# A change to a kernel

A Trainium2 kernel in raw Bass. Each change is traced through the code before it is run; then its result is given, and at the end why.

## The inputs

From the reference program:

~~~python
D_MODEL = 1024
BATCH = 1
SEQ = 512
DEPTH = 2
N_MEM = 256
A_HEADS = 8
A_HEAD_DIM = 64
A_WIDTH = A_HEADS * A_HEAD_DIM
KV_RANK = 128
IDX_HEADS = 8
IDX_DIM = 32
TOPK_MAX = 256
Q_BLOCK = 128
POOL_WINDOWS = (2, 4, 8, 16)
N_POOL_GROUPS = 4
POOL_GROUP = 64
POOL_WIDTH = N_POOL_GROUPS * POOL_GROUP
C_HEADS = 4
C_HEAD_DIM = 64
C_WIDTH = C_HEADS * C_HEAD_DIM
N_BRANCH = 3
REL_BUCKETS = 32
REL_MAX_DIST = 128
D_FF = 2816
EPS = 1e-6
NEG = -1e30
IN_SPLITS = (A_WIDTH, KV_RANK, IDX_HEADS * IDX_DIM, IDX_DIM, IDX_HEADS,
             POOL_WIDTH, C_WIDTH, N_BRANCH * D_MODEL)
IN_WIDTH = sum(IN_SPLITS)
kernel_name = "hybrid_dsa_pool_memattn_macaron"
_drawn_inputs = setup_inputs
def setup_inputs(seed: int = 0) -> dict:
    key = jax.random.key(seed)
    ks = jax.random.split(key, 24)
    f32 = jnp.float32
    L = DEPTH
    def nrm(k, shape, fan_in):
        return jax.random.normal(k, shape, f32) * fan_in ** -0.5
    def gain(k, shape):
        return 1.0 + 0.05 * jax.random.normal(k, shape, f32)
    return {
        "x": jax.random.normal(ks[0], (BATCH, SEQ, D_MODEL), f32),
        "mem": jax.random.normal(ks[1], (BATCH, N_MEM, D_MODEL), f32),
        "rel_bias": 0.5 * jax.random.normal(ks[2], (REL_BUCKETS, A_HEADS), f32),
        "ffn1_norm": gain(ks[3], (L, D_MODEL)),
        "ffn1_w_in": nrm(ks[4], (L, D_MODEL, 2 * D_FF), D_MODEL),
        "ffn1_w_out": nrm(ks[5], (L, D_FF, D_MODEL), D_FF),
        "mix_norm": gain(ks[6], (L, D_MODEL)),
        "w_in": nrm(ks[7], (L, D_MODEL, IN_WIDTH), D_MODEL),
        "kv_norm": gain(ks[8], (L, KV_RANK)),
        "w_uk": nrm(ks[9], (L, KV_RANK, A_HEADS, A_HEAD_DIM), KV_RANK),
        "w_uv": nrm(ks[10], (L, KV_RANK, A_HEADS, A_HEAD_DIM), KV_RANK),
        "w_pool": nrm(ks[11], (L, N_POOL_GROUPS, POOL_GROUP, POOL_GROUP), POOL_GROUP),
        "pool_scale": gain(ks[12], (L, POOL_WIDTH)),
        "mem_norm": gain(ks[13], (L, D_MODEL)),
        "w_mem_kv": nrm(ks[14], (L, D_MODEL, 2 * C_WIDTH), D_MODEL),
        "w_branch_a": nrm(ks[15], (L, A_WIDTH, D_MODEL), A_WIDTH),
        "w_branch_b": nrm(ks[16], (L, POOL_WIDTH, D_MODEL), POOL_WIDTH),
        "w_branch_c": nrm(ks[17], (L, C_WIDTH, D_MODEL), C_WIDTH),
        "w_out": nrm(ks[18], (L, D_MODEL, D_MODEL), D_MODEL),
        "ffn2_norm": gain(ks[19], (L, D_MODEL)),
        "ffn2_w_in": nrm(ks[20], (L, D_MODEL, 2 * D_FF), D_MODEL),
        "ffn2_w_out": nrm(ks[21], (L, D_FF, D_MODEL), D_FF),
        "final_norm": gain(ks[22], (D_MODEL,)),
    }
def setup_inputs(seed=0):
    import zlib
    import numpy as np
    out = dict(_drawn_inputs(seed))
    spreads = {}
    factors = {'kv_norm': 4.947, 'mem_norm': 8.0}
    for name, (base, spread) in spreads.items():
        noise = np.random.default_rng([zlib.crc32(name.encode()), seed]).standard_normal(out[name].shape)
        drawn = base * np.exp(spread * noise) if base else spread * noise
        out[name] = __import__('jax').numpy.asarray(drawn.astype(out[name].dtype))
    for name, factor in factors.items():
        out[name] = (out[name] * factor).astype(out[name].dtype)
    return out
~~~

## The kernel

This version passes the check below. Parts that the changes do not touch are left out, as marked.

~~~python
import math
from collections import namedtuple
from contextlib import ExitStack
import numpy as np
import concourse.bass as bass
from concourse import mybir
F32 = mybir.dt.float32
F32R = mybir.dt.float32r
ALU = mybir.AluOpType
ACT = mybir.ActivationFunctionType
AX = mybir.AxisListType
P = 128
D = 1024
T = 512
L = 2
M = 256
KD = D // P
QB = T // P
H = 8
# ... lines 20 to 35 left out
RAW_SLOTS, SPLIT_SLOTS, BANKS = 2, 4, 4
TH = T // 2
# ... lines 38 to 41 left out
def lay_pairs():
# ... lines 43 to 47 left out
    for pos, (kind, group, at) in enumerate(order):
# ... lines 49 to 52 left out
        unit += 2 * int(kind == "S")
    return flow, count["S"], count["7"], hid, unit
FLOW, N_S, N_K, N_HID, OUT_UNIT = lay_pairs()
OUT_CHUNK = OUT_UNIT
U_FFN = C_FFN = OUT_UNIT + KD
N_GROUP = {"A": 0, "B": 1}
assert N_K % 2 == 0 and U_FFN % 4 == 0
def pair_of(kind, group, at):
# ... lines 61 to 70 stand in the diff
SUMS_AT = {-1: (0,), 1: (1,), 2: (2, 3)}
SUMS_AT_LAUNCH = {1: (0, 1), 2: (2, 3)}
U_MEM, C_MEM = U_FFN, C_FFN
U_IN, C_IN = U_MEM + 4, C_MEM + 4
# ... lines 75 to 77 left out
U_WO, C_WO = U_BA + KD, C_BA + KD
# ... lines 79 to 108 left out
PAIRED = (2, 3)
STEPS = attention_steps()
SOFTMAX = [i for i, s in enumerate(STEPS) if s[0] in "AC"]
# ... lines 112 to 120 left out
    kind, i = slot
# ... lines 122 to 134 left out
    plan, at, scored = {}, 0, 0
    for s in slots:
        kind, i = s
# ... lines 138 to 164 left out
        for _, kind, n, _ in PLAN[slot]:
# ... lines 166 to 175 left out
S_INDEX = {u: n for n, u in enumerate(S_USES)}
# ... lines 177 to 207 left out
def trunk(nc, xT, memT, wA, wO, wC, wM, wR, par, const, hot, out, bias_once, bias_rows):
    ctx = ExitStack()
    with ctx:
        def sb(name, shape, dt=F32, scope=ctx):
            return scope.enter_context(nc.sbuf_tensor(name, shape, dt))
        def sem(name):
            return ctx.enter_context(nc.semaphore(name))
# ... lines 215 to 224 left out
        with ExitStack() as unrounded:
            wS = sb("wS", [P, SPLIT_SLOTS * 8 * P], F32, unrounded)
# ... lines 227 to 232 left out
        rms = sb("rms", [P, T])
        ssq = sb("ssq", [P, T])
        ta = sb("ta", [P, T])
# ... lines 236 to 238 left out
        sg = sb("sg", [P, 2, T])
# ... lines 240 to 244 left out
        with ExitStack() as ffn:
# ... lines 246 to 251 left out
            with ExitStack() as unrounded:
                sumS = sb("sumS", [P, KD, T], F32, unrounded)
            sumL = sb("sumL", [P, KD, T], F32R, ffn)
            with ExitStack() as within:
                keep = sb("keep", [P, 2, T], F32, within)
            ssqH, ssqL = sb("ssqH", [P, T], F32R, ffn), sb("ssqL", [P, T], F32R, ffn)
            mem_rms = sb("mem_rms", [P, M], F32, ffn)
        mem_piece = keep[:, :, :].rearrange("p a (b m) -> p (a b) m", m=M)
# ... lines 260 to 330 left out
        wH_flat, wL_flat = (t[:, :, :].rearrange("p s n -> p (s n)") for t in (wH, wL))
        def half_slot(t, n):
            return t[:, n * 4 * P:(n + 1) * 4 * P]
        def quarter(name):
            at = ("A11", "A12", "A21", "A22").index(name)
            return raw[:, at // 2, (at % 2) * 4 * P:(at % 2) * 4 * P + 4 * P]
        def weights_at(name, g):
            if name == "S3":
                return 4 if g % 2 == 0 else 7
            return {"A11": 0, "A12": 1, "S2": 2, "S1": 3, "A22": 5, "S4": 6}[name]
# ... lines 341 to 346 left out
        def ffn_at(l, f):
            return l * 2 + f
        def sums_at(l, f):
            return SUMS_AT if l or f else SUMS_AT_LAUNCH
        def k_at(l, f, p):
            return ffn_at(l, f) * N_K + p.n
        def s_at(l, f, p):
            return ffn_at(l, f) * N_S + p.n
        def hid_at(l, f, p):
            return ffn_at(l, f) * N_HID + p.hid
        def last_k(l, f):
            return ffn_at(l, f) * N_K + N_K - 1
        def hidden_row(p):
            if p.group == "C":
                hi, lo, n = (earlyH, earlyL, p.at) if p.at < 2 else (far4H, far4L, p.at - 2)
                return hi[:, n, :], lo[:, n, :]
# ... lines 363 to 372 stand in the diff
        def gain(at, k):
            return pr[:, bass.ds(at + k, 1)]
        bank = [ctx.enter_context(nc.psum_tensor(f"bank{i}", [P, 512], F32)) for i in range(BANKS - 2)]
        banks_two = ctx.enter_context(nc.psum_tensor("banks_two", [P, 2, 512], F32))
        bank += [banks_two[:, i, :] for i in range(2)]
        sbank = [ctx.enter_context(nc.psum_tensor(f"sbank{i}", [P, 512], F32)) for i in range(2)]
        tbank = ctx.enter_context(nc.psum_tensor("tbank", [P, 512], F32))
        obank = ctx.enter_context(nc.psum_tensor("obank", [P, 512], F32))
# ... lines 381 to 395 left out
        evacuated = sem("evacuated")
        quarter_landed = {n: sem("quarter_" + n) for n in ("A11", "A21", "A22", "A12")}
        pool_sum = sem("pool_sum")
        a22_copied = sem("a22_copied")
        vector_sum = sem("vector_sum")
        k_rounded = sem("k_rounded")
        late_rounded = sem("late_rounded")
        pool_low = sem("pool_low")
        vector_low = sem("vector_low")
        late_low = sem("late_low")
        product_done = sem("product_done")
        first_copied = sem("first_copied")
        mixed = sem("mixed")
        mixed_two = sem("mixed_two")
        crossed = sem("crossed")
        k_scaled = sem("k_scaled")
        k_sigmoid = sem("k_sigmoid")
# ... lines 413 to 418 stand in the diff
        mem_piece_landed = sem("mem_piece_landed")
        sum_row = sem("sum_row")
        token_sum = sem("token_sum")
# ... lines 422 to 425 left out
        gated = sem("gated")
        hidden_high = sem("hidden_high")
# ... lines 428 to 443 left out
        mem_squared = sem("mem_squared")
        mem_ssq = sem("mem_ssq")
        mem_normed = sem("mem_normed")
# ... lines 447 to 497 left out
        def slot_used(eng, l, f, p, name):
# ... lines 499 to 503 left out
            else:
                before = g - 2 if name == "S3" else g - 1
# ... lines 506 to 511 left out
        class Steps:
            def __init__(self, eng, s):
                self.eng, self.s, self.n = eng, s, 0
            def done(self, ins):
                self.n += 1
                ins.then_inc(self.s, 1)
# ... lines 518 to 526 left out
        def _(sp):
# ... lines 528 to 548 left out
            def layer(l):
# ... lines 550 to 557 left out
                def quarters_free(q, g):
                    if q == "A11":
                        sp.wait_ge(pool_low, pool_lows_to(g, "A11"))
                    elif q == "A12":
                        sp.wait_ge(pool_low, pool_lows_to(g, "A12"))
                        sp.wait_ge(vector_sum, 2 * g + 2)
                    elif q == "A21":
                        sp.wait_ge(pool_sum, 2 * g + 2)
                    else:
                        sp.wait_ge(pool_sum, 2 * g + 2)
                        sp.wait_ge(a22_copied, g + 1)
                def load_seven(f, p, src):
                    g = k_at(l, f, p)
                    for q in ("A11", "A12", "A21", "A22"):
                        s, half = int(q[1]) - 1, int(q[2]) - 1
                        if p.run == 0:
                            sp.wait_ge(split_done, l * UNITS + u_first[f] + p.unit - 2 + s + 1 + RAW_SLOTS)
                        else:
                            quarters_free(q, g - 1)
                        sp.dma_start(quarter(q), src(s)[:, half * 4 * P:half * 4 * P + 4 * P]
                                     ).then_inc(quarter_landed[q], 16)
                def load_mem_piece(group):
                    last = pair_of("K", group, 7)
# ... lines 581 to 586 stand in the diff
                    for p in FLOW:
                        if p.kind == "S":
                            for s in range(2):
                                if p.unit + s < RAW_SLOTS and f == 0:
                                    continue
                                sp.wait_ge(split_done, l * UNITS + unit + p.unit + s + 1)
                                sp.dma_start(raw[:, s, :], wA[l * 88 + 44 * f + 2 * p.at + s, :, :]
                                             ).then_inc(raw_landed[s], 16)
                        elif p.kind == "K":
                            if f == 0 and (p.group, p.at) == ("C", 4):
                                sp.wait_ge(product_done, 7 * k_at(l, f, pair_of("O", "B", 3)) + 7)
                                sp.dma_start(mem[:, :, :], memT).then_inc(mem_loaded, 16)
                            n = l * 88 + 44 * f + 2 * (GROUPS[p.group][0] + p.at)
                            load_seven(f, p, lambda s: wA[n + s, :, :])
                        else:
                            if f == 0 and (p.group, p.at) == ("A", 0):
                                sp.wait_ge(token_ready, 4 * ffn_at(l, f) + 4)
                                sp.dma_start(pr[:, :], par[l, :, :]).then_inc(par_loaded, 16)
# ... lines 605 to 613 left out
                with sp.Fori(0, 2) as j:
                    for i in range(12):
# ... lines 616 to 618 left out
                        if kind < 2:
                            src = wM[bass.ds(l * 48 + j * 8 + (24 + 2 * f + kind), 1), :, :]
                        else:
                            src = wR[bass.ds(l * 16 + j * 4 + f, 1), :, :]
# ... lines 623 to 637 left out
        def _(pool):
# ... lines 639 to 669 left out
            for l in range(L):
# ... lines 671 to 675 left out
                def k_weights(f, p):
                    g = k_at(l, f, p)
                    def low(name):
# ... lines 679 to 683 left out
                        pool.tensor_tensor(half_slot(wL_flat, n), full, half_slot(wH_flat, n).bitcast(F32),
                                           ALU.subtract).then_inc(pool_low, 1)
# ... lines 686 to 688 left out
                    pool.tensor_tensor(half_slot(wS, weights_at("S3", g)), quarter("A11"), quarter("A21"),
                                       ALU.subtract).then_inc(pool_sum, 1)
                    low("A11")
                    low("A12")
                    pool.wait_ge(quarter_landed["A22"], 16 * (g + 1))
                    slot_used(pool, l, f, p, "S1")
                    pool.tensor_tensor(half_slot(wS, weights_at("S1", g)), quarter("A21"), quarter("A22"),
                                       ALU.add).then_inc(pool_sum, 1)
                    low("S3")
                    low("S1")
                def couple_lows(f, p):
                    c, j = couple_at(ffn_at(l, f), p), p.at % 4
                    for i, r in enumerate((2 * j + 1, 2 * j)):
                        pool.wait_ge(couple_sum, 3 * c + 3)
# ... lines 703 to 708 stand in the diff
                            split_piece(l, nth, s, half)
                    for p in FLOW:
                        if p.kind == "S":
                            for u in (p.unit, p.unit + 1):
                                if f == 0 and u < FIRST_PIECES:
                                    continue
                                split(l, (u_first[f] + u) // RAW_SLOTS, l * UNITS + u_first[f] + u, u % SPLIT_SLOTS,
# ... lines 716 to 724 stand in the diff
                        split(l, (first + s) // RAW_SLOTS, l * UNITS + first + s, s, N_OUT * P)
                    units(first, KD, N_OUT * P, skip=1)
                ffn_units(0)
# ... lines 728 to 736 left out
            for k in LAST_BY_POOL:
                pool.tensor_tensor(gate_a[:, k, :], h[:, k, :], rms[:, :], ALU.mult).then_inc(out_ready_pool, 1)
        @block.tensor
        def _(pe):
# ... lines 741 to 809 left out
            for l in range(L):
                def ffn(f, u_from, ssq_count, norm_n):
# ... lines 812 to 821 left out
                    def standard(p):
# ... lines 823 to 829 left out
                        for i in range(2):
# ... lines 831 to 845 left out
                            exact(dst[:, :], u % SPLIT_SLOTS, [(k, k) for k in range(KD)], u0H, u0L,
                                  before=weights).then_inc(unit_used, 1)
# ... lines 848 to 850 left out
                    def product(dst, g, name, token, begin=False, end=False):
                        n = weights_at(name, g)
                        for k in range(4):
                            cols = slice((4 * n + k) * P, (4 * n + k) * P + P)
                            a, b = wH_flat[:, cols], wL_flat[:, cols]
                            hi, lo = token(k)
# ... lines 857 to 876 left out
                    def seven_products(p):
# ... lines 878 to 881 left out
                        if p.kind == "O" and p.at == 0:
                            pe.wait_ge(pair_done, k_at(l, f, pair_of("K", p.group, 7)) + 1)
# ... lines 884 to 887 left out
                        if p.run == 0:
                            pe.wait_ge(token_ready, 4 * ffn_at(l, f) + 4)
                        pe.wait_ge(vector_low, g + 1)
                        product(bank[1][:, high], g, "S2", lambda k: sum_of(p, k, 2), end=True)
                        bank_free(p, 3)
                        pe.wait_ge(pool_low, pool_lows_to(g, "S1"))
# ... lines 894 to 899 stand in the diff
                        product(bank[2][:, high], g, "S4", lambda k: row(p, 4 + k, 1), end=True)
                    def outs():
                        u, c = l * UNITS + unit + OUT_UNIT, l * CHUNKS + chunk + OUT_CHUNK
                        def rows(i, ks):
                            for k in ks:
                                p = pair_of("K", "C", k)
                                if i < 2:
                                    pe.wait_ge(pair_done, k_at(l, f, p) + 1)
                                w = i % SPLIT_SLOTS
                                a, b = wH[:, w, k * P:(k + 1) * P], wL[:, w, k * P:(k + 1) * P]
                                hi, lo = hidden_row(p)
# ... lines 911 to 1169 left out
                for f in range(KD):
# ... lines 1171 to 1176 left out
                    exact(bank[(C_WO + f) % BANKS][:, :], (U_WO + f) % SPLIT_SLOTS, [(k, k) for k in range(KD)],
                          u1H, u1L, before=ready).then_inc(unit_used, 1)
# ... lines 1179 to 1185 left out
        def _(act):
# ... lines 1187 to 1220 left out
            act.activation(bias_table, tbank[0:H, 0:NBIAS], ACT.Copy).then_inc(bias_copied, 1)
            act.wait_ge(bias_copied, 1)
            act.dma_start(bias_once, bias_table).then_inc(bias_stored, 16)
            for l in range(L):
                def ffn(f, root_n):
# ... lines 1226 to 1228 left out
                    def sums_of_tokens(j):
# ... lines 1230 to 1235 left out
                        act.activation(tbank[:, :], h[:, j, :], ACT.Copy, scale=at[0][:, at[1] + j:at[1] + j + 1]
                                       ).then_inc(sum_row, 1)
                        for i in range(2):
                            act.wait_ge(token_sum, 2 * n + (i + 1))
                            act.activation(u1H[:, 2 * j + i, :], sbank[i][:, :], ACT.Copy).then_inc(token_high, 1)
# ... lines 1241 to 1249 stand in the diff
                        act.wait_ge(pool_sum, 2 * g + (1 if name == "S3" else 2))
                        act.activation(half_slot(wH_flat, n), half_slot(wS, n), ACT.Copy).then_inc(k_rounded, 1)
                    def round_quarter(p, name):
                        g = k_at(l, f, p)
                        act.wait_ge(quarter_landed[name], 16 * (g + 1))
                        slot_used(act, l, f, p, name)
                        act.activation(half_slot(wH_flat, weights_at(name, g)), quarter(name), ACT.Copy
                                       ).then_inc(k_rounded, 1)
                    def round_s2(p):
                        g = k_at(l, f, p)
                        act.wait_ge(vector_sum, 2 * g + 2)
                        slot_used(act, l, f, p, "S2")
                        act.activation(half_slot(wH_flat, weights_at("S2", g)), sbank[0][:, :], ACT.Copy
                                       ).then_inc(k_rounded, 1)
                    def round_late(p, name):
                        g = k_at(l, f, p)
# ... lines 1266 to 1273 stand in the diff
                            act.activation(sg[:, 0, :], ta[:, :], ACT.Sigmoid).then_inc(k_sigmoid, 1)
                        else:
                            act.wait_ge(scaled, s_at(l, f, p) + 1)
# ... lines 1277 to 1286 stand in the diff
                        else:
                            act.wait_ge(gated, s_at(l, f, p) + 1)
                            act.activation(hi, src[:, 0:hi.shape[-1]], ACT.Copy).then_inc(hidden_high, 1)
                    def couple_highs(p):
                        c, j = couple_at(ffn_at(l, f), p), p.at % 4
                        for i, r in enumerate((2 * j + 1, 2 * j)):
                            act.wait_ge(couple_sum, 3 * c + 2 + i)
                            act.activation(sumH[:, r, :], sumS[:, r, :], ACT.Copy).then_inc(couple_high, 1)
                    def square_mem(p):
                        act.wait_ge(mem_piece_landed, l * 32 + 16 * N_GROUP[p.group] + 16)
                        act.activation(mem_piece[:, p.at, :], mem_piece[:, p.at, :], ACT.Square).then_inc(mem_squared, 1)
                    def window(last, now, then):
                        seven_then = then is not None and then.kind != "S"
                        seven_now = now is not None and now.kind != "S"
                        if seven_now:
                            round_late(now, "A22")
                        if seven_then:
                            round_quarter(then, "A11")
                        if last is not None and last.kind == "K":
                            sigmoid(last)
                        if seven_now:
# ... lines 1308 to 1327 stand in the diff
                        pairs = [None] + FLOW + [None]
                        for last, now, then in zip(pairs, pairs[1:-1], pairs[2:]):
                            window(last, now, then)
                            for j in sums_at(l, f).get(now.pos, ()):
# ... lines 1332 to 1369 left out
                def exps(i):
# ... lines 1371 to 1374 left out
                    src = sbank[n % 2]
# ... lines 1376 to 1514 left out
                for k in range(KD):
                    src = bank[(C_WO + k) % BANKS][:, :]
# ... lines 1517 to 1545 left out
        def _(dve):
# ... lines 1547 to 1591 left out
            for l in range(L):
                def ffn(f, norm_n):
# ... lines 1594 to 1596 left out
                    def sums_of_tokens(j):
                        n = 4 * ffn_at(l, f) + j
                        at = (cst, K_GAIN) if f == 0 and l == 0 else (pr, G_NEXT if f == 0 else G_FFN2)
                        near, far = (at[0][:, at[1] + k:at[1] + k + 1] for k in (j, 4 + j))
# ... lines 1601 to 1609 left out
                        dve.scalar_tensor_tensor(sbank[0][:, TH:T], h[:, 4 + j, 0:TH], far, sbank[1][:, 0:TH],
                                                 ALU.mult, ALU.subtract).then_inc(token_sum, 1)
                        dve.scalar_tensor_tensor(sbank[1][:, TH:T], h[:, 4 + j, TH:T], far, tbank[:, TH:T],
                                                 ALU.mult, ALU.subtract).then_inc(token_sum, 1)
                        for i in range(2):
                            dve.wait_ge(token_high, 2 * n + (i + 1))
                            dve.wait_ge(token_sum, 2 * n + (i + 1))
                            ins = dve.tensor_tensor(u1L[:, 2 * j + i, :], sbank[i][:, :],
                                                    u1H[:, 2 * j + i, :].bitcast(F32), ALU.subtract)
                        ins.then_inc(token_ready, 1)
                    def sum_two(p):
                        g = k_at(l, f, p)
# ... lines 1622 to 1628 stand in the diff
                        dve.wait_ge(quarter_landed["A12"], 16 * (g + 1))
                        dve.wait_ge(late_low, 2 * g)
                        dve.wait_ge(vector_sum, 2 * g + 1)
                        dve.tensor_tensor(sbank[1][:, :], quarter("A12"), sbank[0][:, :], ALU.subtract
                                          ).then_inc(vector_sum, 1)
                    def low_s2(p):
                        g = k_at(l, f, p)
                        n = weights_at("S2", g)
                        dve.wait_ge(k_rounded, rounds_to(g, "S2"))
                        dve.tensor_tensor(half_slot(wL_flat, n), sbank[0][:, :], half_slot(wH_flat, n).bitcast(F32),
                                          ALU.subtract).then_inc(vector_low, 1)
                    def low_late(p, name):
# ... lines 1641 to 1647 stand in the diff
                        dve.wait_ge(unit_used, unit_at(l, unit + p.unit))
                        dve.tensor_tensor(a, a, rms[:, :], ALU.mult).then_inc(scaled, 1)
                    def twice(t):
                        return t.unsqueeze(1).broadcast_to([P, 2, TH])
                    def halves(t):
                        return t.rearrange("p (a t) -> p a t", a=2)
# ... lines 1654 to 1667 stand in the diff
                    def finish_blocks(p):
# ... lines 1669 to 1681 stand in the diff
                        g = k_at(l, f, p)
# ... lines 1683 to 1699 stand in the diff
                            dve.wait_ge(k_scaled, n + 1)
                            own.done(dve.tensor_tensor(bank[2][:, :], bank[2][:, :], ta[:, :], ALU.mult))
                            own.wait()
                            if p.group == "C":
# ... lines 1704 to 1710 stand in the diff
                        dve.wait_ge(sigmoid_ready, n + 1)
# ... lines 1712 to 1721 stand in the diff
                        else:
# ... lines 1723 to 1750 stand in the diff
                        if last is not None:
                            if last.kind != "S":
                                finish_blocks(last)
                            if last.kind == "O":
                                add_rows(last)
                            else:
                                gate(last)
                        if seven_now:
# ... lines 1759 to 1782 stand in the diff
                        pairs = [None] + FLOW + [None]
                        for last, now, then in zip(pairs, pairs[1:-1], pairs[2:]):
                            window(last, now, then)
                            for j in sums_at(l, f).get(now.pos, ()):
# ... lines 1787 to 1797 left out
                def finish_h(k, ps, sq, scale, n, g, hi, lo):
                    row = (lambda t: t[:, k, :]) if isinstance(k, int) else (
                        lambda t: t[:, bass.ds(k, 1), :].rearrange("p a t -> p (a t)"))
                    dve.scalar_tensor_tensor(ps, ps, scale, row(h), ALU.mult, ALU.add).then_inc(h_added, 1)
# ... lines 1802 to 1826 left out
                def norm_mem():
# ... lines 1828 to 1830 left out
                    for k in range(KD):
                        ins = dve.tensor_tensor(mem[:, k, :], mem[:, k, :], mem_rms[:, :], ALU.mult)
# ... lines 1833 to 1878 left out
                def add_score(s):
# ... lines 1880 to 1883 left out
                    src = sbank[S_INDEX[("score", s, 0)] % 2]
# ... lines 1885 to 1920 left out
                def logits(i):
# ... lines 1922 to 1925 left out
                    src = sbank[n % 2]
# ... lines 1927 to 1936 left out
                    elif kind == "A":
# ... lines 1938 to 1943 left out
                        width, near = P * (a + 1), P * max(a - 1, 0)
# ... lines 1945 to 1986 left out
                def low_turned(i):
# ... lines 1988 to 1993 left out
                    if lows_to(i) == 1:
                        last = SOFTMAX.index(STEPS.index(("A", PAIRED[0] - 1, H - 1)))
# ... lines 1996 to 2012 left out
                for at in SLOTS:
# ... lines 2014 to 2019 left out
                    if kind == "in":
                        off = i if i < N_IN else N_IN + 3 * ((i - N_IN) // 2) + (i - N_IN) % 2
                        cof = i if i < N_IN else N_IN + 4 * ((i - N_IN) // 2) + (i - N_IN) % 2
                        src = bank[(C_IN + cof) % BANKS][:, :]
# ... lines 2024 to 2035 left out
                    else:
# ... lines 2037 to 2041 left out
                        last = bank[(c + 1) % BANKS][:, :]
# ... lines 2043 to 2131 left out
        at = {"q": 0, "ckv": 512, "iq": 640, "misc": 896, "z": 936, "qc": 1192, "gate": 1448}
# ... lines 2133 to 2143 left out
        after = a["ffn1_norm"][l + 1] if l + 1 < L else a["final_norm"]
# ... lines 2145 to 2168 left out
~~~

## The check

Each version is built for the chip and then run in the instruction-level simulator with its race detector on. The run must end, and the outputs must be finite and agree with the reference within bounds. A version can fail by a data race, a semaphore race, a deadlock, NaN or inf, wrong values, a read of memory that it has not written, or a refusal by the build. The simulator fills memory that was never written with NaN and refuses most reads of bytes that still belong to an earlier tile. The race detector takes semaphore waits and drains, with what follows from them, as order. Queue order serves between TensorE's matmuls and transposes, except in the row-tile case below; on another engine it does not order a compute instruction's write after an earlier compute instruction's read, whatever the distance. It also counts as data races, when nothing orders them, two engines on one PSUM bank and 32-partition quadrant, reads included; two matmuls from different row tiles of one tiling mode into one bank and quadrant; and two Pool instructions in which different Q7 cores both read or both write the same 16 partitions, the cores being counted from each operand's start partition. A wait on an engine's compute instruction covers its earlier compute instructions. Most reads of SBUF or PSUM bytes last written under another tensor's name are refused, padding included.

## Change 1, to the kernel above

~~~diff
--- before.py
+++ after.py
@@ -61,10 +61,8 @@
     return next(p for p in FLOW if p.group == group and p.at == at and (p.kind == "O") == (kind == "O"))
 def in_couple(p):
     return p.kind != "O" and p.group in "AB"
-def couples_due(now, last):
-    if now is not None and now.pos in (4, 5):
-        return [FLOW[2 * (now.pos - 4) + 1]]
-    return [last] if last is not None and last.kind == "K" and last.group in "AB" and last.at >= 4 else []
+def second_of(p):
+    return in_couple(p) and p.at >= 4
 def couple_at(ffn, p):
     return ffn * 8 + N_GROUP[p.group] * 4 + p.at % 4
 PRODUCTS = ("A11", "A12", "S2", "S1", "S3", "A22", "S4")
@@ -363,10 +361,10 @@
             if p.at < 4:
                 return near4H[:, p.at, :], near4L[:, p.at, :]
             return far4H[:, p.at - 4, :], far4L[:, p.at - 4, :]
-        def kept(p):
-            return keep[:, p.at % 2, :] if p.at >= 4 else sumS[:, 2 * p.at, :]
-        def a22_bank(g):
-            return (tbank, obank)[g % 2]
+        def made_in(p):
+            return obank if p.kind == "S" else bank[2]
+        def summed(f_at, p):
+            return 3 * couple_at(f_at, p) + (3 if p.at >= 4 else 1)
         u_first, c_first = (0, U_FFN2), (0, C_FFN2)
         def masks(qb):
             return causal if qb == 0 else picks[qb][:, :]
@@ -413,6 +411,8 @@
         k_gated = sem("k_gated")
         k_high = sem("k_high")
         pair_done = sem("pair_done")
+        cross_copied = sem("cross_copied")
+        first_kept = sem("first_kept")
         couple_sum = sem("couple_sum")
         couple_high = sem("couple_high")
         couple_low = sem("couple_low")
@@ -581,6 +581,8 @@
                     sp.wait_ge(pair_done, k_at(l, 0, last) + 1)
                     sp.wait_ge(couple_sum, 3 * couple_at(ffn_at(l, 0), last) + 3)
                     n = 4 * N_GROUP[group]
+                    if n:
+                        sp.wait_ge(mem_ssq, l * KD + n)
                     sp.dma_start(mem_piece[:, :, :], memT[:, n:n + 4, :]).then_inc(mem_piece_landed, 16)
                 def ffn_units(f):
                     unit = u_first[f]
@@ -703,6 +705,18 @@
                         pool.wait_ge(couple_high, 2 * c + i + 1)
                         pool.tensor_tensor(sumL[:, r, :], sumS[:, r, :], sumH[:, r, :].bitcast(F32), ALU.subtract
                                            ).then_inc(couple_low, 1)
+                def add_mem(p):
+                    k = 4 * N_GROUP[p.group] + p.at
+                    pool.wait_ge(mem_squared, l * KD + k + 1)
+                    if k == 0:
+                        if l:
+                            pool.wait_ge(mem_normed, l)
+                        pool.tensor_scalar(mem_rms[:, :], mem_piece[:, p.at, :], 1.0, 0.0, ALU.mult, ALU.add
+                                           ).then_inc(mem_ssq, 1)
+                        return
+                    pool.wait_ge(mem_ssq, l * KD + k)
+                    pool.tensor_tensor(mem_rms[:, :], mem_piece[:, p.at, :], mem_rms[:, :], ALU.add
+                                       ).then_inc(mem_ssq, 1)
                 def ffn_units(f):
                     if f == 0:
                         for nth, (s, half) in enumerate(PIECE_ORDER):
@@ -716,9 +730,11 @@
                                       1024)
                         else:
                             k_weights(f, p)
-                        if p.pos > 0:
-                            for q in couples_due(FLOW[p.pos - 1], FLOW[p.pos - 2] if p.pos > 1 else None):
-                                couple_lows(f, q)
+                        before = FLOW[p.pos - 2] if p.pos >= 2 else None
+                        if before is not None and second_of(before):
+                            couple_lows(f, before)
+                        if before is not None and before.kind == "O" and f == 0:
+                            add_mem(before)
                     first = u_first[f] + OUT_UNIT
                     for s in range(SPLIT_SLOTS):
                         pool.wait_ge(product_done, slots_left(last_k(l, f), s))
@@ -894,6 +910,9 @@
                         product(bank[3][:, low], g, "S1", lambda k: sum_of(p, k, 1), begin=True)
                         product(bank[3][:, high], g, "S3", lambda k: sum_of(p, k, 3), end=True)
                         bank_free(p, 2)
+                        before = FLOW[p.pos - 1]
+                        if before.kind == "K" and in_couple(before):
+                            pe.wait_ge(couple_sum, summed(ffn_at(l, f), before))
                         pe.wait_ge(late_low, 2 * g + 1)
                         product(bank[2][:, low], g, "A22", lambda k: sum_of(p, k, 4), begin=True)
                         pe.wait_ge(late_low, 2 * g + 2)
@@ -1241,9 +1260,9 @@
                     def copy_a22(p):
                         g = k_at(l, f, p)
                         act.wait_ge(quarter_landed["A22"], 16 * (g + 1))
-                        if g >= 2:
-                            act.wait_ge(late_low, 2 * (g - 2) + 1)
-                        act.activation(a22_bank(g)[:, :], quarter("A22"), ACT.Copy).then_inc(a22_copied, 1)
+                        if g:
+                            act.wait_ge(late_low, 2 * (g - 1) + 1)
+                        act.activation(tbank[:, :], quarter("A22"), ACT.Copy).then_inc(a22_copied, 1)
                     def round_sum(p, name):
                         g = k_at(l, f, p)
                         n = weights_at(name, g)
@@ -1266,8 +1285,7 @@
                         act.wait_ge(vector_sum, 2 * g + 2)
                         slot_used(act, l, f, p, name)
                         act.activation(half_slot(wH_flat, weights_at(name, g)),
-                                       (a22_bank(g) if name == "A22" else sbank[1])[:, :], ACT.Copy
-                                       ).then_inc(late_rounded, 1)
+                                       (tbank if name == "A22" else sbank[1])[:, :], ACT.Copy).then_inc(late_rounded, 1)
                     def sigmoid(p):
                         if p.kind == "K":
                             act.wait_ge(k_scaled, hid_at(l, f, p) + 1)
@@ -1277,10 +1295,15 @@
                             act.activation(sg[:, 0, :], banks_of(p)[0][:, :], ACT.Sigmoid).then_inc(sigmoid_ready, 1)
                     def copy_first(p):
                         act.wait_ge(product_done, 7 * k_at(l, f, p) + 1)
-                        act.activation(sg[:, 0, 0:TH], bank[0][:, 0:TH], ACT.Copy).then_inc(first_copied, 1)
+                        act.activation(ta[:, 0:TH], bank[0][:, 0:TH], ACT.Copy).then_inc(first_copied, 1)
+                    def copy_cross(p):
+                        act.wait_ge(mixed, k_at(l, f, p) + 1)
+                        act.activation(ta[:, TH:T], obank[:, TH:T], ACT.Copy).then_inc(cross_copied, 1)
+                    def keep_first(p):
+                        act.activation(sumS[:, 2 * p.at, :], made_in(p)[:, :], ACT.Copy).then_inc(first_kept, 1)
                     def high(p):
                         hi = hidden_row(p)[0]
-                        src = bank[2] if p.group == "C" else kept(p)
+                        src = made_in(p)
                         if p.kind == "K":
                             act.wait_ge(k_gated, hid_at(l, f, p) + 1)
                             act.activation(hi, src[:, 0:hi.shape[-1]], ACT.Copy).then_inc(k_high, 1)
@@ -1308,20 +1331,25 @@
                             round_late(now, "S4")
                         if seven_then:
                             round_quarter(then, "A12")
-                            copy_a22(then)
                         if last is not None and last.kind != "O":
                             high(last)
+                            if in_couple(last) and last.at < 4:
+                                keep_first(last)
                         if seven_now:
                             copy_first(now)
                         if seven_then:
+                            copy_a22(then)
                             round_sum(then, "S3")
                         if now is not None and now.kind == "S":
                             sigmoid(now)
                         if seven_then:
                             round_s2(then)
+                        if seven_now:
+                            copy_cross(now)
+                        if seven_then:
                             round_sum(then, "S1")
-                        for p in couples_due(now, last):
-                            couple_highs(p)
+                        if last is not None and second_of(last):
+                            couple_highs(last)
                         if last is not None and last.kind == "O" and f == 0:
                             square_mem(last)
                     def hidden():
@@ -1622,7 +1650,7 @@
                         dve.wait_ge(pool_sum, 2 * g + 1)
                         dve.wait_ge(a22_copied, g + 1)
                         dve.wait_ge(vector_low, g)
-                        dve.tensor_tensor(sbank[0][:, :], a22_bank(g)[:, :], half_slot(wS, weights_at("S3", g)),
+                        dve.tensor_tensor(sbank[0][:, :], tbank[:, :], half_slot(wS, weights_at("S3", g)),
                                           ALU.subtract).then_inc(vector_sum, 1)
                     def sum_four(p):
                         g = k_at(l, f, p)
@@ -1641,7 +1669,7 @@
                         g = k_at(l, f, p)
                         n = weights_at(name, g)
                         dve.wait_ge(late_rounded, 2 * g + (1 if name == "A22" else 2))
-                        dve.tensor_tensor(half_slot(wL_flat, n), (a22_bank(g) if name == "A22" else sbank[1])[:, :],
+                        dve.tensor_tensor(half_slot(wL_flat, n), (tbank if name == "A22" else sbank[1])[:, :],
                                           half_slot(wH_flat, n).bitcast(F32), ALU.subtract).then_inc(late_low, 1)
                     def scale_first(p):
                         a = banks_of(p)[0][:, :]
@@ -1654,14 +1682,16 @@
                     def mix_first(p):
                         g = k_at(l, f, p)
                         own.wait()
+                        if p.run == 0:
+                            dve.wait_ge(couple_sum, summed(ffn_at(l, f), FLOW[p.pos - 1]))
                         dve.wait_ge(product_done, 7 * g + 3)
                         dve.wait_ge(first_copied, g + 1)
-                        dve.tensor_tensor(halves(ta[:, :]), halves(bank[1][:, :]), twice(sg[:, 0, 0:TH]), ALU.add
+                        dve.tensor_tensor(halves(obank[:, :]), halves(bank[1][:, :]), twice(ta[:, 0:TH]), ALU.add
                                           ).then_inc(mixed, 1)
                     def mix_two(p):
                         g = k_at(l, f, p)
                         dve.wait_ge(product_done, 7 * g + 5)
-                        dve.wait_ge(mixed, g + 1)
+                        dve.wait_ge(cross_copied, g + 1)
                         dve.wait_ge(crossed, g)
                         dve.tensor_tensor(halves(sg[:, 1, :]), halves(bank[3][:, :]), twice(ta[:, TH:T]), ALU.add
                                           ).then_inc(mixed_two, 1)
@@ -1669,13 +1699,12 @@
                         g = k_at(l, f, p)
                         dve.wait_ge(product_done, 7 * g + 7)
                         dve.wait_ge(mixed_two, g + 1)
-                        own.done(dve.tensor_tensor(ta[:, TH:T], bank[2][:, TH:T], sg[:, 1, 0:TH], ALU.add))
+                        own.done(dve.tensor_tensor(obank[:, TH:T], bank[2][:, TH:T], sg[:, 1, 0:TH], ALU.add))
                         own.wait()
-                        scaled_rows = dve.tensor_tensor(ta[:, :], ta[:, :], rms[:, :], ALU.mult)
                         if p.kind == "K":
-                            scaled_rows.then_inc(k_scaled, 1)
+                            dve.tensor_tensor(ta[:, :], obank[:, :], rms[:, :], ALU.mult).then_inc(k_scaled, 1)
                         else:
-                            own.done(scaled_rows)
+                            own.done(dve.tensor_tensor(obank[:, :], obank[:, :], rms[:, :], ALU.mult))
                         dve.tensor_tensor(halves(bank[2][:, :]), banks_two[:, :, 0:TH], twice(sg[:, 1, TH:T]), ALU.add
                                           ).then_inc(crossed, 1)
                     def add_rows(p):
@@ -1683,17 +1712,12 @@
                         dve.wait_ge(crossed, g + 1)
                         own.done(dve.tensor_tensor(bank[2][:, :], bank[2][:, :], rms[:, :], ALU.mult))
                         own.wait()
-                        for i, made in ((0, ta), (1, bank[2])):
+                        for i, made in ((0, obank), (1, bank[2])):
                             row = h[:, 2 * p.at + i, :]
                             own.done(dve.scalar_tensor_tensor(row, made[:, :], 0.5, row, ALU.mult, ALU.add))
                         own.wait()
                         dve.sem_inc(pair_done, 1)
                     def gate(p):
-                        dst = bank[2][:, :] if p.group == "C" else kept(p)
-                        if p.group != "C" and p.at >= 4:
-                            dve.wait_ge(couple_sum, 3 * max(couple_at(ffn_at(l, f), p) - 1, 0))
-                        if f == 0 and (p.group, p.at) == ("B", 4):
-                            dve.wait_ge(mem_ssq, l * KD + 4)
                         if p.kind == "K":
                             g, n = k_at(l, f, p), hid_at(l, f, p)
                             dve.wait_ge(crossed, g + 1)
@@ -1704,7 +1728,7 @@
                                 own.done(dve.tensor_tensor(bank[2][:, :], bank[2][:, :], rms[:, :], ALU.mult))
                                 own.wait()
                             dve.wait_ge(k_sigmoid, n + 1)
-                            dve.tensor_tensor(dst, bank[2][:, :], sg[:, 0, :], ALU.mult).then_inc(k_gated, 1)
+                            dve.tensor_tensor(bank[2][:, :], bank[2][:, :], sg[:, 0, :], ALU.mult).then_inc(k_gated, 1)
                             return
                         n = s_at(l, f, p)
                         a, b = banks_of(p)
@@ -1712,10 +1736,12 @@
                         own.done(dve.tensor_tensor(ta[:, :], a[:, :], sg[:, 0, :], ALU.mult))
                         own.wait()
                         dve.wait_ge(unit_used, unit_at(l, unit + p.unit + 1))
-                        dve.tensor_tensor(dst, b[:, :], ta[:, :], ALU.mult).then_inc(gated, 1)
+                        if p.pos:
+                            dve.wait_ge(couple_sum, summed(ffn_at(l, f), FLOW[p.pos - 1]))
+                        dve.tensor_tensor(obank[:, :], b[:, :], ta[:, :], ALU.mult).then_inc(gated, 1)
                     def low(p):
                         hi, lo = hidden_row(p)
-                        src = (bank[2] if p.group == "C" else kept(p))[:, 0:hi.shape[-1]]
+                        src = made_in(p)[:, 0:hi.shape[-1]]
                         if p.kind == "K":
                             dve.wait_ge(k_high, hid_at(l, f, p) + 1)
                             dve.tensor_tensor(lo, src, hi.bitcast(F32), ALU.subtract).then_inc(pair_done, 1)
@@ -1723,28 +1749,20 @@
                             dve.wait_ge(hidden_high, s_at(l, f, p) + 1)
                             dve.tensor_tensor(lo, src, hi.bitcast(F32), ALU.subtract).then_inc(evacuated, 2)
                     def couple_sums(p):
-                        n, j = 3 * couple_at(ffn_at(l, f), p), p.at % 4
+                        c, j = couple_at(ffn_at(l, f), p), p.at % 4
                         left, right = slice(0, TH), slice(TH, T)
-                        near, cross, own_two = sumS[:, 2 * j, :], sumS[:, 2 * j + 1, :], kept(p)
+                        near, cross, made = sumS[:, 2 * j, :], sumS[:, 2 * j + 1, :], made_in(p)
                         if p.at < 4:
-                            dve.tensor_tensor(near[:, left], near[:, right], near[:, left], ALU.subtract
+                            dve.wait_ge(first_kept, c + 1)
+                            dve.tensor_tensor(near[:, left], made[:, right], near[:, left], ALU.subtract
                                               ).then_inc(couple_sum, 1)
                             return
-                        dve.wait_ge(couple_sum, n + 1)
-                        dve.tensor_tensor(halves(cross), twice(own_two[:, right]), halves(near), ALU.subtract
+                        dve.wait_ge(couple_sum, 3 * c + 1)
+                        dve.tensor_tensor(halves(cross), twice(made[:, right]), halves(near), ALU.subtract
                                           ).then_inc(couple_sum, 1)
-                        dve.wait_ge(couple_sum, n + 2)
-                        dve.tensor_tensor(near[:, right], own_two[:, left], cross[:, left], ALU.subtract
+                        dve.wait_ge(couple_sum, 3 * c + 2)
+                        dve.tensor_tensor(near[:, right], made[:, left], cross[:, left], ALU.subtract
                                           ).then_inc(couple_sum, 1)
-                    def add_mem(p):
-                        k = 4 * N_GROUP[p.group] + p.at
-                        dve.wait_ge(mem_squared, l * KD + k + 1)
-                        if k == 0:
-                            dve.tensor_copy(mem_rms[:, :], mem_piece[:, p.at, :]).then_inc(mem_ssq, 1)
-                            return
-                        dve.wait_ge(mem_ssq, l * KD + k)
-                        dve.tensor_tensor(mem_rms[:, :], mem_piece[:, p.at, :], mem_rms[:, :], ALU.add
-                                          ).then_inc(mem_ssq, 1)
                     def window(last, now, then):
                         seven_then = then is not None and then.kind != "S"
                         seven_now = now is not None and now.kind != "S"
@@ -1759,24 +1777,21 @@
                             low_late(now, "A22")
                         if last is not None and last.kind != "O":
                             low(last)
+                        if last is not None and last.kind == "K" and in_couple(last):
+                            couple_sums(last)
                         if seven_now:
                             low_late(now, "S4")
                         elif now is not None:
                             scale_first(now)
+                        if last is not None and last.kind == "S":
+                            couple_sums(last)
                         if seven_then:
                             sum_two(then)
                             sum_four(then)
                         if seven_now:
                             mix_first(now)
-                        if now is not None and now.pos in (3, 4):
-                            for p in FLOW[2 * (now.pos - 3):2 * (now.pos - 3) + 2]:
-                                couple_sums(p)
-                        if last is not None and last.kind == "K" and in_couple(last):
-                            couple_sums(last)
                         if seven_then:
                             low_s2(then)
-                        if last is not None and last.kind == "O" and f == 0:
-                            add_mem(last)
                         if seven_now:
                             mix_two(now)
                     def hidden():
~~~

### Trace

1. The hunks in order.
- `couples_due` becomes `second_of(p)`: couples with `at >= 4`.
- `kept` and `a22_bank` go. `made_in(p)` is `obank` for S pairs and `bank[2]` otherwise; `summed` gives 3c+1 or 3c+3.
- New semaphores `cross_copied`, `first_kept`.
- SP: the second `mem_piece` load waits `mem_ssq >= l*8+4`.
- Pool gains `add_mem`; `couple_lows` runs for `FLOW[p.pos-2]`.
- PE waits `couple_sum` before writing `bank[2]`.
- ACT: the A22 copy always goes to `tbank`. `copy_first` writes `ta[:, 0:TH]`. New `copy_cross` (`obank` to `ta[:, TH:T]`) and `keep_first` (`made_in` to `sumS[:, 2*at]`). `copy_a22` moves later.
- DVE: `mix_first` and `finish_blocks` write `obank`. `gate` writes `bank[2]` or `obank`. `couple_sums` reads `made_in` and runs right after its pair. `add_mem` leaves DVE.

2. Operand legality. Pool's `add_mem` touches only `mem_rms` and `mem_piece`, both SBUF. Each new DVE instruction has one PSUM tensor input, for instance `bank[1]`+`ta`, `bank[2]`+`sg`, `obank`+`rms`, `b`+`ta`, `made`+`near`, `made`+`cross`. The last line of `gate` reads `bank[2]` and `sg` and writes `bank[2]` in place. All PSUM writes are fp32.

3. Layout of FLOW. `lay_pairs` is left out. The old `couples_due` and the old `FLOW[2*(now.pos-3):...]` for pos 3, 4 put four S pairs at positions 0..3. The old `FLOW[1]`, `FLOW[3]` as second members give the order at = 0, 4, 1, 5. So the first seven-product pair (`run == 0`) is pos 4, with `last` = S pair at 5.

4. `couple_sum` counts. Pos 0 gives 1, pos 1 gives 3, pos 2 gives 4, pos 3 gives 6. These match `summed` = 1, 3, 4, 6. The old K pairs already called `couple_sums(last)` pair by pair with the same 3c arithmetic, so the counts continue in couple order: c = 7 ends at 24, and ffn 1 starts at c = 8 with 25. `first_kept` rises once per couple, so `c + 1` is 1 at c = 0 and 8 at c = 7.

5. `keep_first` has no wait of its own. It follows `high(last)` on ACT, which waits `gated` or `k_gated`, so the write of `made_in` is complete. Does it share the bank with DVE's `low`? This is the question to test.
- ACT: `high(last)` reads `made_in(p)` and increments `hidden_high`. `keep_first(last)` then reads the same bank and increments `first_kept`.
- DVE: `low(p)` waits only `dve.wait_ge(hidden_high, s_at(l, f, p) + 1)` and then reads `src = made_in(p)[...]`.
- `dve.wait_ge(first_kept, c + 1)` stands in `couple_sums`, after `low`.

6. First trip, l = 0, f = 0, window(last = pos 0, now = pos 1, then = pos 2). All three pairs are S.
- DVE: `gate(pos 0)` writes `obank`, so `gated` = 1. Then `low(pos 0)` waits `hidden_high >= 1` and reads `obank`, all 128 partitions.
- ACT: `high(pos 0)` brings `hidden_high` to 1, and `keep_first(pos 0)` reads `obank[:, :]`.
- Between `gate` and `low` DVE runs only the `seven_now` items, which are off here.
- A wait on `high` covers ACT's earlier instructions, not the later `keep_first`. In the other direction, `keep_first` waits on nothing that follows `low`.
- Both reads are released by the end of `high`. The Trainium skill, PSUM — Partial Sum Buffer, states that a ScalarE read and a VectorE read of one bank and quadrant collide. The check counts two engines on one bank and quadrant as a data race, reads included.
- In the old code `high` and `low` read `kept(p)` in SBUF for A/B pairs. For C pairs `high` was ACT's only read of `bank[2]`, and `low` waited for it. The second ACT read is new, and no line orders it.

7. The same for K pairs with `at < 4`. `low(last)` waits `k_high` and reads `bank[2]`, while `keep_first` reads `bank[2]` after `high`. The one DVE wait in between is `low_late(now, "A22")` on `late_rounded >= 2g+1`. That increment comes from `round_late(now, "A22")`, the first item of ACT's window, before `high`. The pair stays unordered for every couple c = 0..7 of each ffn.

8. `obank` reuse among S pairs. `gate(pos 1)` waits `couple_sum >= 1`. That increment is DVE's `couple_sums(pos 0)`, which waited `first_kept >= 1`. It therefore covers `low`, `high` and `keep_first` of pos 0. `mix_first` at `run == 0` waits `summed(pos 3)` = 6, after DVE's last read of `obank`. Both writes are ordered.

9. `obank` in seven-product pairs. `mix_first(g)` writes it and `copy_cross` waits `mixed >= g+1`. `mix_two` waits `cross_copied >= g+1`, and `finish_blocks` waits `mixed_two >= g+1` before writing `obank[:, TH:T]`. The next `mix_first` starts with `own.wait()`, after `own.done` steps in `gate` or `add_rows` that follow the reads of `obank`. That chain closes.

10. `tbank` for A22. `copy_a22(g)` waits `late_low >= 2(g-1)+1`, which is DVE's `low_late(g-1, "A22")`. That instruction waited `late_rounded` and follows `sum_two(g-1)`. For g = 1 the value is 1. `round_late(now, "A22")` waits `vector_sum >= 2g+2`, after `sum_two(g)` has read `tbank`. DVE's `low_late(now, "A22")` and the `gate(last)` before it need only items of ACT's window that stand before `copy_a22(then)`, so no cycle forms. For g = 0, ordering against `sums_of_tokens` rests on lines left out.

11. `ta[:, 0:TH]`. `copy_first(now)` overwrites what `gate(last)` read and what ACT's `sigmoid(last)` read. `high(last)` waits `k_gated`, and that DVE instruction waited `k_sigmoid`, so both reads are covered for K. For S `last`, the wait on `gated` covers DVE's read. For `last.kind == "O"`, DVE's read of `ta[:, TH:T]` in `mix_two(last)` against `copy_cross(now)` is covered by `mixed >= g+1`, a later DVE instruction.

12. PE and `bank[2]`. The wait on `summed(before)` covers `couple_sums`, and through `first_kept` also `keep_first`. DVE issues `couple_sums(last)` before `low_late(now, "S4")`, and of the products of `now` it depends, through ACT's `round_quarter(then, ...)`, at most on A11 and A12, which PE issues before this wait, so this wait can be met.

13. Pool `add_mem`. It chains on `mem_squared >= l*8+k+1` and `mem_ssq >= l*8+k`. For l = 1, k = 0 it waits `mem_normed >= 1`. The SP wait on `mem_ssq >= l*8+4` replaces the wait removed from `gate`. The first lines of `norm_mem` and any other reader of `mem_ssq` are left out.

14. Weighing. Steps 2, 4 and 8 to 13 find no refusal, cycle or miscount in the printed lines. Steps 6 and 7 find ACT's `keep_first` and DVE's `low` reading one PSUM bank with no semaphore path between them. This holds on every schedule and is met at the first S pair of the first ffn, on `obank`. The run is expected to stop there with a data race, a PSUM bank conflict.

Verdict before the run: it fails with a data race (chance of passing: 4 in 100).

### Result

The version failed with a data race.

~~~text
PsumBankConflict: PSUM bank conflict (core 0): DVE READ(obank) and the earlier Activation READ(obank) both use PSUM bank 7, partitions 0-31, and nothing orders them: the earlier instruction is Activation instruction #32 and engine DVE is only synchronized with Activation instructions through #31.
Prior Instruction I-20928 : ACT Activation out=[dt.float32@sumS_set:[[4096, 128], [1, 512]]] in=[dt.float32@obank_set:[[512, 128], [1, 512]], 0, 1, 0] func=ActivationFunctionType.Copy  update:S[first_kept]++1
Current Instruction I-25789 : DVE TensorTensor out=[dt.float32r@near4L_set:[[1024, 128], [1, 256]]] in=[dt.float32@obank_set:[[512, 128], [1, 256]], dt.float32@near4H_set:[[1024, 128], [1, 256]]] op=AluOpType.subtract  update:S[evacuated]+=2
~~~

## Trying a fix

Steps 6 and 7 already found it. The earlier instruction, Activation #32, is `keep_first` reading `obank` and raising `first_kept`; DVE, in `low` writing `near4L`, is synchronized only through #31, the `high` before it. `low` must wait for `first_kept`; that also covers `bank[2]` for K pairs.

~~~diff
--- before.py
+++ after.py
@@ -1743,4 +1743,6 @@
                         hi, lo = hidden_row(p)
                         src = made_in(p)[:, 0:hi.shape[-1]]
+                        if in_couple(p) and p.at < 4:
+                            dve.wait_ge(first_kept, couple_at(ffn_at(l, f), p) + 1)
                         if p.kind == "K":
                             dve.wait_ge(k_high, hid_at(l, f, p) + 1)
~~~

`keep_first` follows `high` at once on ACT and waits for nothing later on DVE, so the earlier wait adds no cycle. Its count, `c + 1`, is the one that `couple_sums` already uses, and it covers the S and the K pairs alike. No space is added. The risk is a fault hidden so far: `mem_normed` counts, the readers of `mem_ssq` in left-out lines, or the reuse of `tbank` and `obank` between phases. Chance of passing: 77 in 100.

The patched version passed the check.

The run confirms that the earlier wait on `first_kept` orders the two reads for the check, and that no fault hidden behind the first one shows; the patched version was not run on a chip. The patch cures the fault. It gives up the unsafe overlap of `low` with `keep_first`, and makes the same wait in `couple_sums` redundant. Another place to mend is ACT: `keep_first` could come before `high`, if it first takes the wait on `gated` or `k_gated` that now stands in `high`.

## Why change 1 failed

The rule comes from the check and agrees with the Trainium skill, PSUM — Partial Sum Buffer: two engines on one bank and quadrant collide, reads included. Before the change, `high` and `low` read `kept(p)` in SBUF for these pairs, where that rule does not apply.

A run on a chip would go wrong when the reads overlap: that page reports status 1004 and wrong read data (not run here).

The trace in hindsight. Steps 5 and 6 decided it, and both hold. Step 2 has one slip of wording: its "last line of `gate`" is the last line of the K branch, while the function's last line writes `obank` from `b` and `ta`.

Step 3 inferred the order of `FLOW` from old code, since `lay_pairs` is left out; step 4's counts and step 14's "first S pair" rest on it. The message confirms an S pair on `obank`, not its position. Step 7's conflict on `bank[2]` was not reached; the patched version covers it with the same wait. The doubts on left-out lines in step 10 (`tbank` at g = 0) and step 13 (`norm_mem`) are settled for the check: the patched version leaves those lines unchanged.

To carry over. When a change adds an engine's access to a PSUM bank after the instruction whose semaphore another engine waits on, check every access by another engine to the same bank and quadrant: some chain of waits must order it before or after the added access, even where both are reads. A wait on the added instruction, or on a later compute instruction of the same engine, does so.
